# A change to a kernel

A Trainium2 kernel in raw Bass. Each change is traced through the code before it is run; then its result is given, and at the end why.

## The inputs

From the reference program:

~~~python
D_MODEL = 1024
BATCH = 1
SEQ = 256
DEPTH = 2
CHUNK = 64
HG_HEADS = 4
HG_DK = 128
HG_W = HG_HEADS * HG_DK
RET_HEADS = 4
RET_DK = 128
RET_DV = 256
RET_QK = RET_HEADS * RET_DK
RET_V = RET_HEADS * RET_DV
ML_HEADS = 4
ML_DK = 128
ML_DV = 256
ML_QK = ML_HEADS * ML_DK
ML_V = ML_HEADS * ML_DV
CONV_W = 4
D_FF = 4 * D_MODEL
EPS = 1e-6
GATE_CAP = 15.0
ROPE_BASE = 10000.0
N_EVEN = (DEPTH + 1) // 2
N_ODD = DEPTH // 2
EVEN_IN = 4 * HG_W + 2 * RET_QK + 2 * RET_V
EVEN_OUT = HG_W + RET_V
ODD_IN = 2 * ML_QK + 2 * ML_V + 2 * ML_HEADS
DEPTH_2 = 1
N_HEADS_ATTN = 8
HEAD_DIM = 64
ATTN_WIDTH = N_HEADS_ATTN * HEAD_DIM
MOBA_BLOCK = 256
MOBA_TOPK = 3
Q_CHUNK = 32
ROPE_THETA = 500000.0
ROT_DIM = HEAD_DIM // 4
CONV_WIDTH = 512
CONV_K = 3
N_BRANCH = 2
IN_COLS = 3 * ATTN_WIDTH + 3 * CONV_WIDTH + N_BRANCH * D_MODEL
N_GROUPS = 4
EXPERTS_PER_GROUP = 8
N_EXPERTS = N_GROUPS * EXPERTS_PER_GROUP
TOPK_IN_GROUP = 2
D_EXPERT = 512
MOE_BLOCK = 128
N_MOD = 6
def setup_inputs(seed=0):
    out = dict(first_inputs(seed))
    for name, value in second_inputs(seed + 1).items():
        if name != "x":
            out[name + "_2"] = value
    return out
def setup_inputs(seed=0):
    import zlib
    import numpy as np
    out = dict(_drawn_inputs(seed))
    spreads = {}
    factors = {'hg_lower_bound': 2.865,
     'od_conv_b': 6.742,
     'b_ada_2': 5.265,
     'g_norm1_2': 8.0,
     'g_norm2_2': 35.877,
     'g_q_2': 64.0,
     'g_k_2': 64.0,
     'conv_b_2': 64.0,
     'b_rg_2': 64.0,
     'b_re_2': 64.0,
     'w_pa_2': 3.709}
    for name, (base, spread) in spreads.items():
        noise = np.random.default_rng([zlib.crc32(name.encode()), seed]).standard_normal(out[name].shape)
        drawn = base * np.exp(spread * noise) if base else spread * noise
        out[name] = __import__('jax').numpy.asarray(drawn.astype(out[name].dtype))
    for name, factor in factors.items():
        out[name] = (out[name] * factor).astype(out[name].dtype)
    return out
~~~

## The kernel

This version passes the check below. Parts that the changes do not touch are left out, as marked.

~~~python
from contextlib import ExitStack
import numpy as np
import concourse.bass as bass
from concourse import mybir
F32 = mybir.dt.float32
ALU = mybir.AluOpType
ACT = mybir.ActivationFunctionType
AX = mybir.AxisListType
P = 128
T = 256
TT = T // P
D = 1024
KT = D // P
FF = 4096
EPS = 1e-6
NB = 512
# ... lines 17 to 21 left out
NE, NG, EG, DE = 32, 4, 8, 512
# ... lines 23 to 34 left out
B_MLP0 = B_EV_OUT + EV_OUT
B_OD_IN = B_MLP0 + MLP_B
B_OD_OUT = B_OD_IN + OD_IN
B_MLP1 = B_OD_OUT + OD_OUT
B_IN2 = B_MLP1 + MLP_B
B_PA = B_IN2 + 8
B_PB = B_IN2 + 10
B_IN2_AT = [B_IN2 + b for b in (0, 1, 2, 3, 4, 5, 6, 7, 9, 11)]
# ... lines 43 to 48 stand in the diff
C_PLACE = C_ONE + P
C_STEP = C_PLACE + 64
C_AHEAD = C_STEP + 8
C_TRI = C_AHEAD + 64
C_NEG = C_TRI + P
C_SEL = C_NEG + 3 * P
C_CS2 = C_SEL + 4 * P
C_KEEP = C_CS2 + 4 * 8
# ... lines 57 to 84 left out
QUADS = NE // GRP
# ... lines 86 to 121 left out
    half = 8
    inv = (500000.0 ** (-np.arange(0, 2 * half, 2, dtype=np.float32) / np.float32(2 * half))).astype(np.float32)
    ang = (pos[:, None] * inv[None, :]).astype(np.float32)
    for tt in range(TT):
# ... lines 126 to 147 left out
    for tt in range(TT):
# ... lines 149 to 151 left out
def block_program(nc, A, out):
    ctx = ExitStack()
    with ctx:
        sems = {}
        def sem(name):
            if name not in sems:
                sems[name] = ctx.enter_context(nc.semaphore(name))
            return sems[name]
# ... lines 160 to 163 left out
        X = sb("x_rows", P, TT, D)
        XA = sb("arena", P, TT * D + KT * T + AR_END)
        XH = XA[:, 0:TT * D + KT * T]
        XN = XH[:, 0:TT * D].rearrange("p (t n) -> p t n", t=TT)
        HT = XH[:, TT * D:TT * D + KT * T].rearrange("p (k t) -> p k t", k=KT)
# ... lines 169 to 173 left out
        CK = sb("constants", P, C_KEEP)
        GC = sb("g_cols", P, R_END)
        BC = sb("b_ada_cols", P, 48)
        MC = sb("mod_cols", P, 4, KT)
        GM = sb("gain_cols", P, 2, KT)
        ST = sb("stats", P, 256)
        HN = sb("head_gains", P, 128 + 256 + 256 + 128)
        RB = sb("router_bias", P, NG + NE)
        WR = sb("router_weights", P, KT, NG + NE)
        WG = sb("gate_weights", P, KT, 8)
        G4 = sb("gate_bias", 36, 4)
        PS = ctx.enter_context(nc.psum_tensor("PS", [P, 8, NB], F32))
# ... lines 186 to 239 left out
        AWH = [v.rearrange("p (k n) -> p k n", k=KT // ADA_PARTS)
# ... lines 241 to 280 left out
        MR = HT[:, 4:6, :].rearrange("p k t -> p (k t)")
        GY = PRF[:, 8 * K1:10 * K1].rearrange("p (t n) -> p t n", t=TT)
        YA1 = HT[:, 0:2, :].rearrange("p k t -> p (k t)")
        YSQ = [HT[:, 4:8, :].rearrange("p k t -> p (k t)"), PRF[:, 6 * K1:7 * K1]]
        CWC, SEL, RK = [HN[:, i * TT * NE:(i + 1) * TT * NE].rearrange("p (t e) -> p t e", t=TT) for i in range(3)]
        XG = X[:, 0, :].rearrange("p (k t) -> p k t", k=KT)
        SGU, HIDR = X[:, 1, 0:NB], X[:, 1, NB:D]
        HIDT = GA[:, 0, 0:NB].rearrange("p (k t) -> p k t", k=4)
        SWT = GA[:, 0, NB:NB + T]
        SEL1 = GA[:, 0, NB + T:D].rearrange("p (t e c) -> p t e c", t=TT, e=GRP)
# ... lines 291 to 296 stand in the diff
        ONE = CK[:, C_ONE:C_ONE + P]
        def colb(ap, n):
            return ap.unsqueeze(2).to_broadcast([P, ap.shape[1], n])
        def midb(ap, n):
            return ap.unsqueeze(1).to_broadcast([P, n, ap.shape[1]])
        def moe_slot(j):
            s = moe_block_slot(j)
            if s < WSLOTS:
# ... lines 305 to 326 left out
        def wn(s):
            return W[:, s, :].rearrange("p (k n) -> p k n", k=KT)
# ... lines 329 to 345 left out
        def small_loads(ld):
            ld("head_in", HN[:, 0:128], A["ev_hg_norm_g"][0].partition_broadcast(P))
            ld("head_in", HN[:, 128:384], A["ev_ret_norm_g"][0].partition_broadcast(P))
            ld("head_in", HN[:, 384:640], A["od_ml_norm_g"][0].partition_broadcast(P))
            ld("head_in", HN[:, 640:704], A["g_q_2"][0].partition_broadcast(P))
            ld("head_in", HN[:, 704:768], A["g_k_2"][0].partition_broadcast(P))
            ld("router_in", RB[:, 0:NG], A["b_rg_2"][0].partition_broadcast(P))
            ld("router_in", RB[:, NG:NG + NE], A["b_re_2"][0].partition_broadcast(P))
            ld("router_in", WR[:, :, 0:NG], A["w_rg_2"][0].rearrange("(p k) n -> p k n", p=P))
            ld("router_in", WR[:, :, NG:NG + NE], A["w_re_2"][0].rearrange("(p k) n -> p k n", p=P))
            ld("gate_in", WG[:, :, :], A["od_w_in"][0, :, 6 * NB:6 * NB + 8].rearrange("(k p) n -> p k n", p=P))
            ld("by_rows_in", BC[:, 24:40].rearrange("p (a k) -> p a k", a=2),
               A["b_ada_2"][0, 3 * D:5 * D].rearrange("(a p k) -> p a k", a=2, k=KT))
            ld("by_rows_in", BC[:, 40:48], A["g_norm2_2"][0].rearrange("(p k) -> p k", k=KT))
# ... lines 360 to 363 left out
        def _(sp):
            def load(b, src):
                s = slot_of(b)
                if b >= SLOTS:
                    sp.wait_ge(sem("block_used"), b - SLOTS + 1)
# ... lines 369 to 372 left out
            sp.dma_start(IDN, A["keep"][:, 0:P]).then_inc(sem("row0_in"), 16)
            sp.dma_start(X[:, 0, :], xv[:, 0, :]).then_inc(sem("x0_in"), 16)
            sp.dma_start(wn(0)[:, 0:4, :], first[:, 0:4, :]).then_inc(sem("first_low"), 16)
            sp.dma_start(X[:, 1, :], xv[:, 1, :]).then_inc(sem("x1_in"), 16)
            sp.dma_start(wn(0)[:, 4:8, :], first[:, 4:8, :]).then_inc(sem("slot0_full"), 16)
            def ld(name, dst, src):
                sp.dma_start(dst, src).then_inc(sem(name), 16)
# ... lines 380 to 401 left out
            def ada_load(l, i):
                n = ADA * ADA_PARTS * l + i
                if i >= len(AWH):
                    sp.wait_ge(sem("ada_free"), n - len(AWH) + 1)
                k = slice(i % ADA_PARTS * (KT // ADA_PARTS), (i % ADA_PARTS + 1) * (KT // ADA_PARTS))
                src = n_type(A["w_ada_2"][0], n // ADA_PARTS * NB)[:, k, :]
                sp.dma_start(AWH[i % len(AWH)], src).then_inc(sem(f"ada{i % len(AWH)}_full"), 16)
# ... lines 409 to 436 left out
            def slot_free(j, before):
                sp.wait_ge(sem("block_used"), before + (B_MOE + (j - NSLOT) // GRP * GRP + GRP))
            def last_load(x, half):
                e, at = NE - GRP + x, slice(half * NB, (half + 1) * NB)
                src = w2f[e * DE:(e + 1) * DE].rearrange("(p k) n -> p k n", p=P)
                dst = moe_slot(MOE_BLOCKS - GRP + x).rearrange("p (k n) -> p k n", k=4)
                sp.dma_start(dst[:, :, at], src[:, :, at]).then_inc(sem(f"last{half}_full"), 16)
            def round_loads(first, before, r):
                for j in range(first, NSLOT):
                    expert_load(j)
                for i, piece in enumerate(PIECES_OF_FIRST):
                    if i < 2:
                        sp.wait_ge(sem("first_rows"), 2 * r + 1 + i)
# ... lines 450 to 461 left out
            sp.wait_ge(sem("block_used"), B_PB + 1)
            expert_load(1)
            expert_load(2)
            sp.wait_ge(sem("block_used"), B_IN2_AT[9] + 1)
            expert_load(3)
            expert_load(4)
            sp.wait_ge(sem("part_sum"), len(SEVEN))
            expert_load(5)
            sp.wait_ge(sem("merged"), 2)
            expert_load(6)
            sp.wait_ge(sem("mg_T"), 3)
            expert_load(7)
# ... lines 474 to 480 stand in the diff
            sp.dma_start(EARLY_ROWS[1], early[:, 1, :]).then_inc(sem("early_full"), 16)
            sp.dma_start(PRF[:, 2 * BW:2 * BW + 2 * D].rearrange("p (k n) -> p k n", k=2), early[:, 2:4, :])\
              .then_inc(sem("early_full"), 16)
            round_loads(NSLOT, 0, 0)
            n_rounds = rounds(sp)
            with sp.If(n_rounds > 1):
                with sp.Fori(1, n_rounds) as r:
                    sp.wait_ge(sem("block_used"), r * MOE_BLOCKS + B_MOE)
                    round_loads(0, r * MOE_BLOCKS, r)
            out_v = out[0].rearrange("(t p) n -> p t n", p=P)
            for half in range(2):
                at = slice(half * NB, (half + 1) * NB)
                for tt in range(TT):
                    if half and tt:
                        sp.wait_ge(sem("x_final1"), 1)
                    else:
                        sp.wait_ge(sem("x_final0"), 2 * half + tt + 1)
                    sp.dma_start(out_v[:, tt, at], X[:, tt, at]).then_inc(sem("out_stored"), 16)
            sp.wait_ge(sem("out_stored"), 64)
        @block.gpsimd
        def _(pool):
            powers = [0]
            def power(a, b, n, name, count):
                powers[0] += 1
                pool.wait_ge(sem(name), count)
                nc.gpsimd.tensor_scalar(ST[:, a:b], ST[:, a:b], 1.0 / n, EPS, ALU.mult, ALU.add)\
                    .then_inc(sem("mean_ready"), 1)
                pool.wait_ge(sem("mean_ready"), powers[0])
                nc.gpsimd.tensor_tensor(ST[:, a:b], ST[:, a:b], ST[:, 192:192 + b - a], ALU.pow)\
                    .then_inc(sem("rstd_ready"), 1)
            def mean_power(at, other, name, count):
                powers[0] += 1
                pool.wait_ge(sem(name), count)
# ... lines 514 to 516 left out
                pool.wait_ge(sem("mean_ready"), powers[0])
                nc.gpsimd.tensor_tensor(ST[:, at:at + 1], ST[:, at:at + 1], ST[:, 192:193], ALU.pow)\
                    .then_inc(sem("rstd_ready"), 1)
# ... lines 520 to 527 left out
            def gains(r, name, count):
                pool.wait_ge(sem(name), count)
# ... lines 530 to 532 left out
            nc.gpsimd.memset(HT[:, 0, :], 1.0).then_inc(sem("filled"), 1)
# ... lines 534 to 547 left out
            for tt in range(TT):
                cos = midb(MX[:, M_CS + tt * 64:M_CS + tt * 64 + 64], 8)
                sin = midb(MX[:, M_CS + 128 + tt * 64:M_CS + 128 + tt * 64 + 64], 8)
# ... lines 551 to 557 left out
            pool.sem_inc(sem("rope_done"), 1)
# ... lines 559 to 562 left out
            gains(1, "res_done", 1)
            seam_powers(2)
            for tt in range(TT):
                power(16 + 4 * tt, 20 + 4 * tt, RV_D, "mix_sq", tt + 3)
            gains(2, "mix_T", 10)
            seam_powers(3)
            gains(3, "res_done", 3)
            seam_powers(4)
# ... lines 571 to 576 stand in the diff
            def quad(bank, srcs):
                for j, s in enumerate(srcs):
                    last = nc.tensor.transpose(PS[:, bank, j * P:(j + 1) * P], s, IDN)
                return last
            def tile_transposes(n, tt):
                for half in range(2):
                    pe.wait_ge(sem("xn_ready"), 4 * n + 2 * tt + half + 1)
                    quad(4 + 2 * tt + half, [XN[:, tt, (4 * half + j) * P:(4 * half + j + 1) * P] for j in range(4)])\
                        .then_inc(sem("xT_ready"), 1)
            def keep_warm(bank, n):
                for _ in range(n):
                    mm(PS[:, bank, :], IDN, CK[:, 0:NB], start=True, stop=True)
            def open_rows(tt, halves=(0, 1)):
                for half in halves:
                    mm(PS[:, 2 * tt + half, :], IDN, X[:, tt, half * NB:(half + 1) * NB],
                       start=True, stop=False, skip_group_check=True)
            def columns_ready(norm, tt, k):
                if norm >= 4:
                    pe.wait_ge(sem(("hT_ready", "hT_high")[k // 4]),
                               (20, 0)[k // 4] + 8 * (norm - 4) + 4 * tt + k % 4 + 1)
                elif k in ((0, 2, 4), (0, 4))[tt]:
                    pe.wait_ge(sem("hT_ready"), 5 * norm + (k // 2 + 1, k // 4 + 4)[tt])
            proj_n = [0]
            def proj_block(b, norm=None, behind=None):
# ... lines 601 to 607 left out
                for tt in range(TT):
                    for k in range(KT):
                        if norm is not None:
                            columns_ready(norm, tt, k)
                        if norm is not None and tt == 0 and k == (6 if norm else 5):
                            tile_transposes(norm, 1)
                        if n == 0 and tt == 0 and k == 4:
                            pe.wait_ge(sem("slot0_full"), 16)
                        last = mm(PS[:, 2 * (n % 2) + tt, :], HT[:, k, tt * P:(tt + 1) * P], wn(s)[:, k, :],
                                  start=(k == 0), stop=(k == KT - 1))
# ... lines 618 to 621 left out
            def first_cols(b, norm):
# ... lines 623 to 628 left out
                for tt in range(TT):
                    for j in range(4):
                        if tt == 0 and j == 3:
                            tile_transposes(norm, 1)
                        for k in range(KT):
                            if j == 0:
                                columns_ready(norm, tt, k)
# ... lines 636 to 638 left out
                            last = mm(PS[:, 2 * (n % 2) + j // 2, at:at + P], wn(s)[:, k, j * P:(j + 1) * P],
# ... lines 640 to 643 left out
            def seven_block(b, behind_first=None, ahead_of_last=None):
# ... lines 645 to 651 left out
                def product(at, lhs, rhs, first):
                    for k in range(4):
                        last = mm(at, lhs[:, k, :], rhs[:, k, :], start=(first and k == 0), stop=(k == 3),
                                  skip_group_check=not first)
# ... lines 656 to 660 left out
                product(x, HT[:, 0:4, 0:P], b11, True).then_inc(sem("proj_part"), 1)
# ... lines 662 to 671 left out
                product(z, HT[:, 4:8, 0:P], b21, True).then_inc(sem("proj_part"), 1)
# ... lines 673 to 676 left out
                product(x, HT[:, 4:8, P:T], t4, False).then_inc(sem("block_used"), 1)
                proj_n[0] += 1
            def seven_cols(b, ahead_of_last=None):
# ... lines 680 to 696 left out
                product(x, b11, HT[:, 0:4, 0:P], True).then_inc(sem("proj_part"), 1)
# ... lines 698 to 705 left out
                product(z, b21, HT[:, 4:8, 0:P], True).then_inc(sem("proj_part"), 1)
# ... lines 707 to 710 left out
                product(x, t4, HT[:, 4:8, P:T], False).then_inc(sem("block_used"), 1)
                proj_n[0] += 1
            def seven_out(b, lhs):
# ... lines 714 to 718 left out
                def product(at, rows, cols, first):
                    for k in range(2):
                        last = mm(at, rows[:, k, :], cols[:, k, :], start=(first and k == 0), stop=(k == 1),
                                  skip_group_check=not first)
# ... lines 723 to 757 left out
            def row_modulation(l, j):
                if j == 0:
                    pe.wait_ge(sem("y_rows"), 3 * l + 2)
                mm(PS[:, 2 + j, :], ONE, AC[:, 4 + j, :], start=True, stop=True).then_inc(sem("mod_rows"), 1)
            def out_block(b, lhs, k0, first, last_k, tile1=(), between=None):
# ... lines 763 to 773 left out
                for name, count in tile1:
                    pe.wait_ge(sem(name), count)
# ... lines 776 to 793 left out
            nc.tensor.transpose(PS[:, 0, 0:8], ROWS[0:8, 0:P], IDN[0:8, 0:8]).then_inc(sem("cols_ready"), 1)
# ... lines 795 to 908 left out
            def seven_up(l, g):
# ... lines 910 to 926 left out
                product(x, b11, HT[:, 0:4, 0:P], True).then_inc(sem("proj_part"), 1)
# ... lines 928 to 937 left out
                product(z, b21, HT[:, 4:8, 0:P], True).then_inc(sem("proj_part"), 1)
                pe.wait_ge(sem("part_read"), 4 * m + 4)
                pe.wait_ge(sem("col_sums"), 3 * m + 3)
                product(x, t4, HT[:, 4:8, P:T], False).then_inc(sem("block_used"), 1)
# ... lines 942 to 1040 left out
            for q in range(4):
                tt, half = q // 2, q % 2
                quad(4 + q, [PR[:, tt, (4 * half + j) * P:(4 * half + j + 1) * P] for j in range(4)])\
# ... lines 1044 to 1046 left out
            def logits(h):
# ... lines 1048 to 1051 left out
                mm(PS[:, bank, 0:P], T2[pr, h // 2, 0:P], T2[pr, 4 + h // 2, 0:P], start=True, stop=True)
                mm(PS[:, bank, P:3 * P], T2[pr, h // 2, P:T], T2[pr, 4 + h // 2, 0:T], start=True, stop=True)\
# ... lines 1054 to 1060 left out
            for q in range(6):
                if q >= 4:
                    pe.wait_ge(sem("at_pT"), q - 3)
                quad(4 + q % 4, [flat[:, 4 * q + j, :] for j in range(4)]).then_inc(sem("at_pT_raw"), 1)
            seven_block(B_IN2_AT[6])
            pe.wait_ge(sem("at_pT"), 6)
            for tt in range(TT):
                for h in range(AH):
                    o = PS[:, 6 + tt, h * AD:(h + 1) * AD]
                    v = slice(1024 + h * AD, 1024 + (h + 1) * AD)
                    for st in range(tt + 1):
                        last = mm(o, APT[:, 3 * h + tt + st, :], PR[:, st, v], start=(st == 0), stop=(st == tt))
            last.then_inc(sem("mix_out"), 1)
            pe.wait_ge(sem("u_ready"), 1)
            for tt in range(TT):
                quad(4 + tt, [PR[:, tt, 1536 + j * P:1536 + (j + 1) * P] for j in range(4)])\
# ... lines 1077 to 1080 left out
            for tt in range(TT):
                quad(4 + tt, [YA[:, tt, j * P:(j + 1) * P] for j in range(4)]).then_inc(sem("ya_T_raw"), 1)
            for tt in range(TT):
                quad(6 + tt, [PR[:, tt, 2048 + j * P:2048 + (j + 1) * P] for j in range(4)])\
# ... lines 1085 to 1089 left out
            seven_out(B_PB, YBT)
            def merged_T(half):
                pe.wait_ge(sem("merged"), half + 1)
                for tt in range(TT):
                    c = 3072 + half * NB
                    quad(4 + 2 * tt + half, [PR[:, tt, c + j * P:c + (j + 1) * P] for j in range(4)])\
                        .then_inc(sem("mg_T_raw"), 1)
# ... lines 1097 to 1125 stand in the diff
                          **when)
            counted(PS[:, 4, 0:P], CK[:, C_CAU:C_CAU + P], 0, start=True, stop=True)
            counted(PS[:, 4, P:2 * P], ONE, 0, start=True, stop=False)
            counted(PS[:, 4, P:2 * P], CK[:, C_CAU:C_CAU + P], 1, start=False, stop=True)\
                .then_inc(sem("places_raw"), 1)
            counted(PS[:, 5, 0:P], ONE, 0, start=True, stop=False)
            counted(PS[:, 5, 0:P], ONE, 1, start=False, stop=True).then_inc(sem("places_raw"), 1)
            mm(PS[:, 7, 0:P], IDN, CK[:, 0:P], start=True, stop=True)
            def gather(dts=range(KT)):
                for dt in dts:
                    for tt in range(TT):
                        last = mm(PS[:, 6 + dt // 4, (dt % 4) * P:(dt % 4 + 1) * P], XN[:, tt, dt * P:(dt + 1) * P],
# ... lines 1138 to 1140 left out
            def scatter(half, last_quad=False, at=slice(0, NB), done=True):
                for tt in range(TT):
                    last = mm(PS[:, 2 * tt + half, at], SWT[:, tt * P:(tt + 1) * P],
                              YSB[:, half * NB:(half + 1) * NB][:, at],
                              start=False, stop=last_quad, skip_group_check=True)
                    if last_quad and done:
                        last.then_inc(sem(("moe_half0", "moe_right0", "moe_half0", "moe_right1")[2 * tt + half]), 1)
            def quad_of_experts(q, r, first_round):
# ... lines 1149 to 1159 left out
                for kind in range(2):
# ... lines 1161 to 1163 left out
                    for k in range(KT):
                        if kind == 0:
                            pe.wait_ge(sem(("ex_xg0", "ex_xg1")[k // 4]), 4 * n + k % 4 + 1)
                        for x in range(GRP):
                            w = moe_slot(q * QB + kind * GRP + x).rearrange("p (k n) -> p k n", k=KT)
                            last = mm(PS[CAP * x:CAP * (x + 1), 4 + kind, :], XG[:, k, CAP * x:CAP * (x + 1)],
                                      w[:, k, :], start=(k == 0), stop=(k == KT - 1), tile_position=(0, CAP * x))
                        if q == 0 and kind == 0 and k in (1, 3):
                            last.then_inc(sem("first_rows"), 1)
                        if q == 0 and kind == 0 and k == 1:
                            gather(range(5, KT))
# ... lines 1175 to 1181 left out
                for j in range(4):
                    last = nc.tensor.transpose(PS[:, 4, j * P:(j + 1) * P], HIDR[:, j * P:(j + 1) * P], IDN)
                last.then_inc(sem("ex_T"), 1)
                pe.wait_ge(sem("ex_weights"), n + 1)
                for tt in range(TT):
                    last = nc.tensor.transpose(PS[:, 5, tt * P:(tt + 1) * P],
                                               SELW[:, tt, :, :].rearrange("p e c -> p (e c)"), IDN)
# ... lines 1189 to 1195 left out
                for half in range(2):
                    if last_quad:
                        if half:
# ... lines 1199 to 1201 left out
                            keep_warm(4, 1)
# ... lines 1203 to 1206 left out
                    for bank, col, width in parts:
                        for kk in range(4):
                            for x in range(GRP):
# ... lines 1210 to 1212 left out
                                last = mm(PS[CAP * x:CAP * (x + 1), bank, 0:width],
                                          HIDT[:, kk, CAP * x:CAP * (x + 1)],
                                          w[:, half * NB + col:half * NB + col + width], start=(kk == 0),
                                          stop=(kk == 3), tile_position=(0, CAP * x))
                        if bank == 7 and last_quad:
                            last.then_inc(sem("ex_quarter"), 1)
                    if half == 0:
# ... lines 1220 to 1225 stand in the diff
                    quad_of_experts(q, r, first_round)
                pe.wait_ge(sem("ex_y1"), (r + 1) * (QUADS + 1) - 1)
                scatter(1, True, slice(0, T), done=False)
                pe.wait_ge(sem("ex_y1"), (r + 1) * (QUADS + 1))
                scatter(1, True, slice(T, NB))
            expert_round(0, True)
            n_rounds = rounds(pe)
# ... lines 1233 to 1236 left out
        def _(act):
            a = nc.scalar.activation
            chain = [0]
            def link(ins):
                chain[0] += 1
                ins.then_inc(sem("act_step"), 1)
                act.wait_ge(sem("act_step"), chain[0])
            n_proj = [0]
            def evac(cols, func, scale=1.0):
# ... lines 1246 to 1248 left out
                a(PR[:, :, cols:cols + NB], src, func, scale=scale).then_inc(sem("proj_taken"), 1)
# ... lines 1250 to 1262 left out
            def part(b, i):
# ... lines 1264 to 1267 left out
                a(part_rows(b)[:, at:at + T], src, ACT.Copy).then_inc(sem("part_read"), 1)
# ... lines 1269 to 1271 left out
            def out_part(b, i):
                m = SEVEN.index(b)
                act.wait_ge(sem("proj_part"), 5 * m + i + 1)
                a(out_parts()[(0, 2, 1, 3)[i]], PS[:, 6 if i == 1 else 4, :], ACT.Copy).then_inc(sem("part_read"), 1)
            def finish(b, cols, func=ACT.Copy, scale=1.0):
# ... lines 1277 to 1279 left out
                last = a(PR[:, 1, cols:cols + T], PS[:, 2 * (n % 2), 0:T], func, scale=scale)
                if func != ACT.Copy or scale != 1.0:
                    top, low = PR[:, 0, cols:cols + NB], PR[:, 1, cols + T:cols + NB]
                    a(top, top, func, scale=scale)
                    last = a(low, low, func, scale=scale)
# ... lines 1285 to 1302 left out
            def stream_square(n, i):
                tt, at, to = PIECES[i]
                act.wait_ge(sem("x_new"), 3 * (n - 1) + i + 1)
                a(XN[:, tt, at], X[:, tt, at], ACT.Square, scale=D ** -0.5, accum_out=ST[:, to:to + 1])\
                    .then_inc(sem("x_sq"), 1)
            nc.scalar.dma_start(ROWS[0:8, 0:P], ROW_LOADS[0][2]).then_inc(sem("row0_in"), 16)
            act.wait_ge(sem("x0_in"), 16)
            a(XN[:, 0, :], X[:, 0, :], ACT.Square, scale=D ** -0.5, accum_out=ST[:, 0:1]).then_inc(sem("x_sq"), 1)
            act.wait_ge(sem("cols_ready"), 1)
            a(GC[:, 0:8], PS[:, 0, 0:8], ACT.Copy).then_inc(sem("cols_taken"), 1)
# ... lines 1313 to 1337 left out
            a(BC[:, 0:24], PS[:, 5, 0:24], ACT.Copy).then_inc(sem("cols_taken"), 1)
# ... lines 1339 to 1372 left out
            a(S01, PS[:, 4, :].rearrange("p (h t) -> p h t", h=4), ACT.Copy).then_inc(sem("hg_s01"), 1)
# ... lines 1374 to 1380 left out
            for q in range(4):
                tt, half = q // 2, q % 2
                act.wait_ge(sem("ret_T_raw"), q + 1)
                a(RT[:, 4 * half:4 * half + 4, tt * P:(tt + 1) * P],
                  PS[:, 4 + half, :].rearrange("p (h t) -> p h t", h=4), ACT.Copy).then_inc(sem("ret_T"), 1)
            parts(B_EV_IN + 9)
            finish(B_EV_IN + 9, 9 * NB, ACT.Silu)
            def high_half(n, tt):
                act.wait_ge(sem("gm_ready"), n - 3)
                act.wait_ge(sem("xT_ready"), 4 * n + 2 * tt + 2)
                for k in range(4, KT):
                    a(HT[:, k, tt * P:(tt + 1) * P], PS[:, 5 + 2 * tt, (k - 4) * P:(k - 3) * P],
                      ACT.Identity, bias=MC[:, 2 * (n - 4), k:k + 1], scale=GM[:, n - 4, k:k + 1])\
                        .then_inc(sem("hT_high"), 1)
            def shifted_norm(n):
                for tt in range(TT):
                    high_half(n, tt)
            n_mix = [0]
            def mix_evac(quads):
                for bank, tt, _, tile0 in quads:
                    n_mix[0] += 1
                    act.wait_ge(sem("mix_T_raw"), n_mix[0])
                    a(YT[:, tile0:tile0 + 4, tt * P:(tt + 1) * P],
                      PS[:, bank, :].rearrange("p (h t) -> p h t", h=4), ACT.Copy).then_inc(sem("mix_T"), 1)
# ... lines 1405 to 1407 left out
            def mlp(l, base):
# ... lines 1409 to 1432 left out
                sums, rows = PS[:, 7, :], MR
                if l:
                    sums = sums.rearrange("q (p k) -> q k p", k=KT)
                    rows = rows.rearrange("q (k p) -> q k p", k=KT)
                a(rows, sums, ACT.Copy).then_inc(sem("mod_step"), 1)
                act.wait_ge(sem("y_part"), 6 * l + 1)
                a(YA1, PS[:, 0, :], ACT.Copy).then_inc(sem("y_p1"), 1)
            def mixer_square(n):
                act.wait_ge(sem("y_done"), n)
                a(XN[:, 0, :].rearrange("p (a b) -> p a b", a=2), PS[:, 0:2, :], ACT.Square,
                  scale=D ** -0.5, accum_out=ST[:, 2:3]).then_inc(sem("y_sq"), 1)
# ... lines 1444 to 1477 left out
            a(GR[:, 0, :], PS[0:4, 7, 0:T], ACT.Tanh, bias=G4[0:4, 2:3], scale=1.0 / GCAP).then_inc(sem("g_tanh"), 1)
            act.wait_ge(sem("g_tanh"), 2)
            act.sem_inc(sem("gates_taken"), 1)
# ... lines 1481 to 1489 left out
            a(GR[:, 6, :], GR[:, 5, :], ACT.Exp, scale=-1.0).then_inc(sem("gates_done"), 1)
# ... lines 1491 to 1496 left out
            a(HBW, HBW, ACT.Exp, scale=-1.0).then_inc(sem("wexp"), 1)
# ... lines 1498 to 1528 left out
            for q in range(4):
                tt, half = q // 2, q % 2
                act.wait_ge(sem("qk_T_raw"), q + 1)
                a(T2[:, 4 * half:4 * half + 4, tt * P:(tt + 1) * P],
                  PS[:, 4 + q, :].rearrange("p (h t) -> p h t", h=4), ACT.Copy).then_inc(sem("qk_T"), 1)
# ... lines 1534 to 1536 left out
            def logit_exps(h):
                a(AS[:, h, 0:P], AS[:, h, 0:P], ACT.Exp, bias=ST[:, 32 + h:33 + h], scale=AD ** -0.5,
                  accum_out=ST[:, 48 + h:49 + h]).then_inc(sem("at_exp"), 1)
                a(AS[:, h, P:3 * P], AS[:, h, P:3 * P], ACT.Exp, bias=ST[:, 40 + h:41 + h], scale=AD ** -0.5,
# ... lines 1541 to 1554 left out
            for q in range(6):
                act.wait_ge(sem("at_pT_raw"), q + 1)
                a(APT[:, 4 * q:4 * q + 4, :], PS[:, 4 + q % 4, :].rearrange("p (h t) -> p h t", h=4), ACT.Copy)\
                    .then_inc(sem("at_pT"), 1)
            parts(IN[6])
            for tt in range(TT):
                act.wait_ge(sem("u_T_raw"), tt + 1)
                a(UTv[:, :, 2 + tt * P:2 + (tt + 1) * P], PS[:, 4 + tt, :].rearrange("p (h t) -> p h t", h=4),
                  ACT.Copy).then_inc(sem("u_T"), 1)
# ... lines 1564 to 1568 left out
            for tt in range(TT):
                act.wait_ge(sem("ya_T_raw"), tt + 1)
                a(YAT[:, :, tt * P:(tt + 1) * P], PS[:, 4 + tt, :].rearrange("p (h t) -> p h t", h=4), ACT.Copy)\
                    .then_inc(sem("ya_T"), 1)
            for tt in range(TT):
                act.wait_ge(sem("u_T_raw"), tt + 3)
                a(BGT[:, :, tt * P:(tt + 1) * P], PS[:, 6 + tt, :].rearrange("p (h t) -> p h t", h=4), ACT.Copy)\
# ... lines 1576 to 1583 left out
            out_part(B_PB, 2)
            out_part(B_PB, 3)
            parts(IN[9])
            for half in range(2):
                if half:
                    finish(IN[9], 9 * NB, ACT.Sigmoid)
                for tt in range(TT):
                    act.wait_ge(sem("mg_T_raw"), 2 * half + tt + 1)
# ... lines 1592 to 1600 stand in the diff
                    a(XG[:, k, :], PS[:, 6, k * P:(k + 1) * P], ACT.Identity, bias=MC[:, 2, k:k + 1],
                      scale=GM[:, 1, k:k + 1]).then_inc(sem("ex_xg0"), 1)
            def quad_of_experts(n, last_quad):
                act.wait_ge(sem("block_used"), n * QB + (B_MOE + GRP))
                a(SGU, PS[:, 4, :], ACT.Silu).then_inc(sem("ex_silu"), 1)
                act.wait_ge(sem("ex_T"), n + 1)
                a(HIDT, PS[:, 4, :].rearrange("p (k t) -> p k t", k=4), ACT.Copy).then_inc(sem("ex_hT"), 1)
                if not last_quad:
# ... lines 1609 to 1625 left out
            for tt in range(TT):
                a(X[:, tt, 0:NB], PS[:, 2 * tt, :], ACT.Copy).then_inc(sem("x_final0"), 1)
            act.wait_ge(sem("moe_right0"), n_rounds)
            a(X[:, 0, NB:D], PS[:, 1, :], ACT.Copy).then_inc(sem("x_final0"), 1)
        @block.vector
        def _(dve):
            v = nc.vector
            chain = [0]
            def link(ins):
                chain[0] += 1
                ins.then_inc(sem("dve_step"), 1)
                dve.wait_ge(sem("dve_step"), chain[0])
            def tell(ins, name, value):
                ins.then_inc(sem(name), 1)
                dve.wait_ge(sem(name), value)
            rstd_n = [0]
            def rstd():
                rstd_n[0] += 1
                dve.wait_ge(sem("rstd_ready"), rstd_n[0])
            norm_n = [0]
            def scaled_by_rows(tt):
                rstd()
                rows = X[:, tt, :].rearrange("t (p k) -> t k p", k=KT)
                for half in range(2):
                    v.tensor_scalar(XN[:, tt, half * NB:(half + 1) * NB].rearrange("t (k p) -> t k p", k=4),
                                    rows[:, 4 * half:4 * half + 4, :], ST[:, tt:tt + 1], None, ALU.mult)\
                        .then_inc(sem("xn_ready"), 1)
            def scaled_rows(tt):
                rstd()
                for at in (slice(0, NB), slice(NB, D)):
                    v.tensor_scalar(XN[:, tt, at], X[:, tt, at], ST[:, tt:tt + 1], None, ALU.mult)\
                        .then_inc(sem("xn_ready"), 1)
            def transposed(tt, gain, shift=None):
                n = norm_n[0]
                if n < 2 and tt == 0:
                    dve.wait_ge(sem("cols_taken"), n + 1)
                for half in range(2):
                    q = 2 * tt + half
                    dst = HT[:, 4 * half:4 * half + 4, tt * P:(tt + 1) * P]
                    src = PS[:, 4 + q, :].rearrange("p (k t) -> p k t", k=4)
                    if shift is None:
                        dve.wait_ge(sem("xT_ready"), 4 * n + q + 1)
                        if q == 0:
                            v.tensor_tensor(dst[:, 0:2, :], src[:, 0:2, :], colb(gain[:, 0:2], P), ALU.mult)\
                                .then_inc(sem("hT_ready"), 1)
                            v.tensor_tensor(dst[:, 2:4, :], src[:, 2:4, :], colb(gain[:, 2:4], P), ALU.mult)\
                                .then_inc(sem("hT_ready"), 1)
                        else:
                            v.tensor_tensor(dst, src, colb(gain[:, 4 * half:4 * half + 4], P), ALU.mult)\
                                .then_inc(sem("hT_ready"), 1)
                    elif half == 0:
                        dve.wait_ge(sem("xT_ready"), 4 * n + q + 1)
                        for j in range(4):
                            v.tensor_scalar(dst[:, j, :], src[:, j, :], gain[:, j:j + 1], shift[:, j:j + 1],
                                            ALU.mult, ALU.add).then_inc(sem("hT_ready"), 1)
                if tt:
                    norm_n[0] += 1
            LEFT, RIGHT = slice(0, NB), slice(NB, D)
            def scaled(r, tt, at, count):
                if r % 2:
                    link(v.tensor_tensor(GY[:, tt, at], XN[:, tt, at], GB[:, at], ALU.mult))
                else:
                    dve.wait_ge(sem("y_sq"), 3 * r + count)
# ... lines 1689 to 1693 left out
            def second_added(r):
# ... lines 1695 to 1697 left out
                dve.sem_inc(sem("res_done"), 1)
# ... lines 1699 to 1710 left out
            def row_halves(b):
                a11, a12, a21, a22 = HT[:, 0:4, 0:P], HT[:, 4:8, 0:P], HT[:, 0:4, P:T], HT[:, 4:8, P:T]
                s1, s2, s3, s4 = row_sums(b)
                if b < B_IN2:
                    dve.wait_ge(sem("hT_ready"), 5 * norm_n[0])
                else:
                    dve.wait_ge(sem("hT_ready"), 20 + 4 * TT)
                    dve.wait_ge(sem("hT_high"), 4 * TT)
# ... lines 1719 to 1787 left out
            def head_norm(src, sq, groups, width, g, gate, tmp, name, value, gate_at=None):
                v.tensor_reduce(ST[:, 16:16 + groups], sq, AX.X, ALU.add).then_inc(sem("sums_ready"), 1)
# ... lines 1790 to 1798 left out
                dve.sem_inc(sem(name), 1)
# ... lines 1800 to 1957 left out
            def ada_sums(l, i):
# ... lines 1959 to 1967 left out
                dve.sem_inc(sem("ada_free"), 1)
# ... lines 1969 to 2058 left out
            dve.sem_inc(sem("conv_done"), 1)
# ... lines 2060 to 2068 left out
            dve.sem_inc(sem("wexp_in"), 1)
# ... lines 2070 to 2141 left out
            dve.sem_inc(sem("qk_ready"), 1)
# ... lines 2143 to 2149 left out
            for h in range(AH):
# ... lines 2151 to 2153 left out
                if h % 4 == 3:
                    hs = slice(h - 3, h + 1)
                    top = ST[:, 32:48].rearrange("p (a h) -> p a h", a=2)[:, :, hs]
                    link(v.tensor_reduce(top[:, 0, :], AS[:, hs, 0:P], AX.X, ALU.max))
                    link(v.tensor_reduce(top[:, 1, :], AS[:, hs, P:3 * P], AX.X, ALU.max))
                    tell(v.tensor_scalar(top, top, -(AD ** -0.5), None, ALU.mult), "at_max", h // 4 + 1)
# ... lines 2160 to 2164 left out
            tell(v.tensor_tensor(PR[:, :, 1536:2048], PR[:, :, 1536:2048], PR[:, :, 2560:3072], ALU.mult),
# ... lines 2166 to 2172 left out
            tell(v.tensor_tensor(YA.rearrange("p t (h d) -> p (t h) d", h=AH),
                                 PS[:, 6:8, :].rearrange("p b (h d) -> p (b h) d", h=AH),
                                 colb(ST[:, 48:64], AD), ALU.mult), "ya_ready", 1)
# ... lines 2176 to 2200 left out
            dve.sem_inc(sem("pa_taken"), 1)
# ... lines 2202 to 2208 left out
            for half in range(2):
                if half:
                    part_sums(IN[9], 9 * NB)
                dve.wait_ge(sem("proj_taken"), E0 + 9 + half)
                for tt in range(TT):
                    link(v.tensor_tensor(gb[half][:, tt, :], gb[half][:, tt, :], sums[half][tt], ALU.mult))
                tell(v.tensor_tensor(ga[half], ga[half], gb[half], ALU.add), "merged", half + 1)
            def gated_residual(i, tt, at, name, count):
                dve.wait_ge(sem(name), count)
# ... lines 2218 to 2236 stand in the diff
                at += 128
                flat = scratch[:, at:at + a * b * c]
                if c == 1:
                    return flat.rearrange("p (a b) -> p a b", a=a)
                return flat.rearrange("p (a b c) -> p a b c", a=a, b=b)
            def ranks(x, width, at):
                other = x.unsqueeze(2).to_broadcast([P, TT, width, width])
                own = x.unsqueeze(3).to_broadcast([P, TT, width, width])
                ahead = CK[:, C_AHEAD:C_AHEAD + 64].rearrange("p (a b) -> p a b", a=8)[:, 0:width, 0:width]
# ... lines 2246 to 2249 left out
                link(v.tensor_reduce(rank, by, AX.X, ALU.add))
                return rank
            hg = st(0, TT, NG)
            link(v.tensor_scalar(hg, ranks(gl, NG, 16), 0.5, None, ALU.is_lt))
            sel = st(64, TT, EG, NG)
            link(v.tensor_tensor(sel, el.rearrange("p t g e -> p t e g"),
                                 hg.unsqueeze(2).to_broadcast([P, TT, EG, NG]), ALU.mult))
            le = st(128, TT, EG)
            link(v.tensor_reduce(le, sel, AX.X, ALU.add))
# ... lines 2259 to 2261 left out
            def by_expert(x):
                return x.unsqueeze(2).to_broadcast([P, TT, NG, EG])
            of_group = hg.unsqueeze(3).to_broadcast([P, TT, NG, EG])
            def table(t):
                return t.rearrange("p t (g e) -> p t g e", g=NG)
            tell(v.tensor_tensor(table(SEL), of_group, by_expert(both), ALU.mult), "chosen", 1)
            link(v.tensor_reduce(ST[:, 64:66], gl, AX.X, ALU.max))
            tell(v.tensor_tensor(ST[:, 72:80].rearrange("p (t g) -> p t g", t=TT), gl, colb(ST[:, 64:66], NG),
                                 ALU.subtract), "r_rows", 1)
            PLACE = CK[:, C_PLACE:C_PLACE + CAP].unsqueeze(1).unsqueeze(1).to_broadcast([P, TT, GRP, CAP])
# ... lines 2272 to 2276 left out
            link(v.tensor_tensor(RK, PS[:, 4, 0:2 * P].rearrange("p (t e) -> p t e", t=TT)[:, :, 0:NE], SEL, ALU.mult))
            places(0)
            dve.wait_ge(sem("places_raw"), 2)
            link(v.tensor_reduce(ST[:, 0:1], PS[:, 5, 0:NE], AX.X, ALU.max))
            link(v.tensor_reduce(ST[:, 66:68], le, AX.X, ALU.max))
            link(v.tensor_scalar(h1, rank, 0.5, None, ALU.is_lt))
            link(v.scalar_tensor_tensor(le, h1, -BIG, le, ALU.mult, ALU.add))
            link(v.tensor_reduce(ST[:, 68:70], le, AX.X, ALU.max))
            tell(v.tensor_tensor(ST[:, 96:98], ST[:, 68:70], ST[:, 66:68], ALU.subtract), "r_rows", 2)
            link(v.tensor_tensor(h2, both, h1, ALU.subtract))
            def take_gather(n):
                dve.wait_ge(sem("ex_gather"), n * 2 + 2)
                for k in range(4):
                    v.tensor_scalar(XG[:, 4 + k, :], PS[:, 7, k * P:(k + 1) * P], GM[:, 1, 4 + k:5 + k],
                                    MC[:, 2, 4 + k:5 + k], ALU.mult, ALU.add).then_inc(sem("ex_xg1"), 1)
            take_gather(0)
            dve.wait_ge(sem("r_exp"), 2)
            link(v.tensor_reduce(ST[:, 100:102], ST[:, 80:88].rearrange("p (t g) -> p t g", t=TT), AX.X, ALU.add))
# ... lines 2295 to 2336 left out
            dve.sem_inc(sem("rounds"), 1)
# ... lines 2338 to 2351 left out
            v.tensor_copy(X[:, 1, NB:D], PS[:, 3, :]).then_inc(sem("x_final1"), 1)
# ... lines 2353 to 2371 left out
~~~

## The check

Each version is built for the chip and then run in the instruction-level simulator with its race detector on. The run must end, and the outputs must be finite and agree with the reference within bounds. A version can fail by a data race, a semaphore race, a deadlock, NaN or inf, wrong values, a read of memory that it has not written, or a refusal by the build. The simulator fills memory that was never written with NaN and refuses most reads of bytes that still belong to an earlier tile.

## Change 1, to the kernel above

~~~diff
--- before.py
+++ after.py
@@ -43,6 +43,7 @@
 B_WO = B_IN2 + IN2 + PA + PB
 B_MOE = B_WO + WO
 ADA = 6
+RSTD_OF_LAST_NORM = 26
 C_ID = 0
 C_CAU = C_ID + P
 C_ONE = C_CAU + P
@@ -291,6 +292,7 @@
         SELW = HN[:, 512:768].rearrange("p (t e c) -> p t e c", t=TT, e=GRP)
         YSB = PRF[:, 2 * BW:2 * BW + D]
         EARLY_ROWS = {1: CK[:, C_TRI:C_TRI + D], 2: YSB, 3: PRF[:, 2 * BW + D:2 * BW + 2 * D]}
+        SHIFT = HN[:, 512:512 + NG + NE]
         RNDS = sb_i("rounds", P, 1)
         CS = ST[:, 104:112]
         IDN = CK[:, C_ID:C_ID + P]
@@ -474,7 +476,7 @@
             for c in range(2):
                 sp.wait_ge(sem("block_used"), B_WO + c + 1)
                 expert_load(8 + c)
-            sp.wait_ge(sem("router_raw"), 1)
+            sp.wait_ge(sem("router_raw"), 3)
             expert_load(10)
             sp.wait_ge(sem("mg_T"), 4)
             early = w2f[(GRP - 1) * DE:GRP * DE].rearrange("(p k) n -> p k n", p=P)
@@ -571,6 +573,7 @@
             for tt in range(TT):
                 power(128 + 16 * tt, 144 + 16 * tt, AD, "sums_ready", 3 + tt)
             norm_powers(5)
+            assert powers[0] == RSTD_OF_LAST_NORM
         @block.tensor
         def _(pe):
             mm = nc.tensor.matmul
@@ -1097,29 +1100,36 @@
             seven_block(B_IN2_AT[9], ahead_of_last=lambda: merged_T(0))
             for half in range(2):
                 pe.wait_ge(sem("mg_T"), 2 * half + 1)
+                if half:
+                    pe.wait_ge(sem("router_folded"), 1)
+                    mm(PS[:, 4, 0:NG + NE], ONE, SHIFT, start=True, stop=True).then_inc(sem("router_raw"), 1)
                 out_block(B_WO + half, MT, 4 * half, half == 0, half == 1,
                           tile1=[("mg_T", 2 * half + 2), ("proj_taken", E0 + IN2)],
                           between=None if half else lambda: merged_T(1))
+            def row_transposes(tt, half):
+                rows = X[:, tt, :].rearrange("t (p k) -> t k p", k=KT)
+                quad(4 + 2 * tt + half, [rows[:, 4 * half + j, :] for j in range(4)]).then_inc(sem("xT_ready"), 1)
             def router(tt):
-                for i, k in enumerate((0, 4, 1, 5, 2, 6, 3, 7)):
-                    columns_ready(5, tt, k)
-                    last = mm(PS[:, 2, tt * 64:tt * 64 + NG + NE], HT[:, k, tt * P:(tt + 1) * P], WR[:, k, :],
-                              start=(i == 0), stop=(i == KT - 1), skip_group_check=True)
-                return last
-            tile_transposes(5, 0)
+                for k in range(KT):
+                    if k % 4 == 0:
+                        pe.wait_ge(sem(("hT_high", "hT_ready")[tt]), (9, 29)[tt] + k // 4)
+                    last = mm(PS[:, 4 + tt, 0:NG + NE], HT[:, k, tt * P:(tt + 1) * P], WR[:, k, :],
+                              start=(k == 0), stop=(k == KT - 1))
+                last.then_inc(sem("router_raw"), 1)
+            pe.wait_ge(sem("router_folded"), 2)
             pe.wait_ge(sem("x_new"), 13)
-            open_rows(0)
-            pe.wait_ge(sem("router_in"), 64)
+            row_transposes(0, 0)
+            row_transposes(0, 1)
             pe.wait_ge(sem("x_new"), 14)
+            row_transposes(1, 0)
+            open_rows(0, (0,))
+            pe.wait_ge(sem("x_new"), 15)
+            row_transposes(1, 1)
             router(0)
-            tile_transposes(5, 1)
-            router(1).then_inc(sem("router_raw"), 1)
-            pe.wait_ge(sem("x_new"), 15)
-            open_rows(1, (1,))
-            pe.wait_ge(sem("router_taken"), 1)
-            open_rows(1, (0,))
-            keep_warm(5, 1)
-            mm(PS[:, 5, 0:384], IDN, CK[:, 0:384], start=True, stop=True)
+            router(1)
+            open_rows(0, (1,))
+            open_rows(1)
+            keep_warm(6, 2)
             pe.wait_ge(sem("chosen"), 1)
             def counted(at, lhs, tt, **when):
                 return mm(at.rearrange("p (a e) -> p a e", e=NE), lhs, SEL[:, tt, :].unsqueeze(1).to_broadcast([P, 4, NE]),
@@ -1220,6 +1230,7 @@
                         last.then_inc(sem("ex_y_raw"), 1)
                 last.then_inc(sem("block_used"), GRP)
             def expert_round(r, first_round):
+                pe.wait_ge(sem("xn_ready"), 24)
                 pe.wait_ge(sem("ex_places"), r * QUADS + 1)
                 gather(range(5))
                 for q in range(QUADS):
@@ -1592,9 +1603,18 @@
                     a(MT[:, 4 * half:4 * half + 4, tt * P:(tt + 1) * P],
                       PS[:, 4 + 2 * tt + half, :].rearrange("p (h t) -> p h t", h=4), ACT.Copy)\
                         .then_inc(sem("mg_T"), 1)
-            for i in range(3):
-                stream_square(5, i)
-            shifted_norm(5)
+            stream_square(5, 0)
+            stream_square(5, 1)
+            for half in range(2):
+                act.wait_ge(sem("xT_ready"), 21 + half)
+                a(HT[:, 4 * half:4 * half + 4, 0:P], PS[:, 4 + half, :].rearrange("p (k t) -> p k t", k=4), ACT.Copy)\
+                    .then_inc(sem("hT_high"), 1)
+            stream_square(5, 2)
+            act.wait_ge(sem("rstd_ready"), RSTD_OF_LAST_NORM)
+            rows = X[:, 1, :].rearrange("t (p k) -> t k p", k=KT)
+            for half in range(2):
+                a(XN[:, 1, half * NB:(half + 1) * NB].rearrange("t (k p) -> t k p", k=4),
+                  rows[:, 4 * half:4 * half + 4, :], ACT.Copy, scale=ST[:, 1:2]).then_inc(sem("xn_ready"), 1)
             def take_gather(n):
                 act.wait_ge(sem("ex_gather"), n * 2 + 1)
                 for k in range(4):
@@ -2218,19 +2238,30 @@
                 y = PS[:, 2 * tt:2 * tt + 2, :].rearrange("p a b -> p (a b)")[:, at]
                 link(v.tensor_tensor(XN[:, tt, at], y, GA[:, 0, at], ALU.mult))
                 tell(v.tensor_tensor(X[:, tt, at], X[:, tt, at], XN[:, tt, at], ALU.add), "x_new", 13 + i)
+            scratch = HN[:, 192:768]
+            dve.wait_ge(sem("router_in"), 64)
+            shifted = scratch[:, 0:KT * (NG + NE)].rearrange("p (k n) -> p k n", k=KT)
+            link(v.tensor_tensor(shifted, WR[:, :, :], colb(MC[:, 2, :], NG + NE), ALU.mult))
+            tell(v.tensor_reduce(SHIFT, shifted.rearrange("p k n -> p n k"), AX.X, ALU.add), "router_folded", 1)
+            v.tensor_tensor(WR[:, :, :], WR[:, :, :], colb(GM[:, 1, :], NG + NE), ALU.mult)
+            dve.wait_ge(sem("router_raw"), 1)
+            tell(v.tensor_tensor(RB[:, :], RB[:, :], PS[:, 4, 0:NG + NE], ALU.add), "router_folded", 2)
             gated_residual(0, 0, slice(0, D), "y_done", 5)
             gated_residual(1, 1, LEFT, "y_done", 6)
             scaled_by_rows(0)
             gated_residual(2, 1, RIGHT, "block_used", B_WO + WO)
-            transposed(0, GM[:, 1, :], MC[:, 2, :])
-            scaled_by_rows(1)
-            transposed(1, GM[:, 1, :], MC[:, 2, :])
-            dve.wait_ge(sem("router_raw"), 1)
-            scratch = HN[:, 192:768]
+            for half in range(2):
+                dve.wait_ge(sem("xT_ready"), 23 + half)
+                v.tensor_copy(HT[:, 4 * half:4 * half + 4, P:T],
+                              PS[:, 6 + half, :].rearrange("p (k t) -> p k t", k=4)).then_inc(sem("hT_ready"), 1)
             L = scratch[:, 0:TT * (NG + NE)].rearrange("p (t n) -> p t n", t=TT)
-            link(v.tensor_tensor(L, PS[:, 2, 0:128].rearrange("p (t n) -> p t n", t=2)[:, :, 0:NG + NE],
-                                 midb(RB[:, :], TT), ALU.add))
-            dve.sem_inc(sem("router_taken"), 1)
+            for tt in range(TT):
+                if tt:
+                    rstd()
+                dve.wait_ge(sem("router_raw"), tt + 2)
+                last = v.scalar_tensor_tensor(L[:, tt, :], PS[:, 4 + tt, 0:NG + NE], ST[:, tt:tt + 1], RB[:, :],
+                                              ALU.mult, ALU.add)
+            link(last)
             gl = L[:, :, 0:NG]
             el = L[:, :, NG:NG + NE].rearrange("p t (g e) -> p t g e", g=NG)
             def st(at, a, b, c=1):
~~~

### Trace

1. The hunks, in diff order.
- The constant RSTD_OF_LAST_NORM = 26 is added.
- SHIFT is a new view, HN columns 512 to 552.
- SP waits for `router_raw` 3 instead of 1 before `expert_load(10)`.
- Pool asserts `powers[0] == RSTD_OF_LAST_NORM`.
- PE adds a 40-column product of ONE and SHIFT into bank 4 before the second out_block. It transposes raw X into banks 4 to 7 and puts the router in banks 4 and 5. The order of `open_rows` and the warm-up bank change.
- `expert_round` gains a wait for `xn_ready` 24.
- ACT copies banks 4 and 5 to HT tile 0 and scales XN tile 1.
- DVE folds shift and gain into RB and WR, copies banks 6 and 7 to HT tile 1, and forms L with a scalar_tensor_tensor per tile.

2. Is the algebra the same? The old row was h = x·rstd·GM + MC, then h·WR + RB. The new one is rstd·(x·(GM·WR)) + (RB + sum of MC·WR). SHIFT sums over k on each partition, and the product with ONE adds the partitions and repeats the sum on each row. WR is loaded with "(p k) n -> p k n", so slice k on partition p is column 8p + k. `rows = X[:, tt, :].rearrange("t (p k) -> t k p", k=KT)` selects that same column. The algebra agrees.

3. Fold buffers. `scratch` starts at 192, so `shifted` is HN 192 to 512 (8·40 = 320 columns). SHIFT at 512 to 552 does not overlap it. The selection tables take 3·64 = 192 columns, ending at 192. L takes HN 192 to 272, after `shifted` is dead. SELW at 512 to 768 overlaps SHIFT. PE's read of SHIFT ends with `router_raw` 1, for which DVE waits before it goes on, so a DVE write of SELW is ordered behind it.

4. Who guards WR and RB? The four router loads give 64 on `router_in`, and DVE waits for that before it reads. PE's own wait is gone, but `pe.wait_ge(sem("router_folded"), 2)` follows DVE's. The WR multiply has no increment of its own. It stands on DVE before the RB add that raises `router_folded` to 2, and the DVE queue is strict FIFO with a drain between operations. The two instructions write different buffers, and the printed `finish` on ACT likewise signals only its last instruction. No specific hazard comes from it here.

5. Can the fold deadlock? DVE reaches `router_folded` 1 after `merged` 2 without needing the second out_block. PE waits for it only at half = 1, after `merged_T(1)` was issued inside the first out_block. DVE then waits for `router_raw` 1, which PE posts right after that wait. The chain ends.

6. Bank 4 at the shift product: `merged_T(0)` used banks 4 and 6, and `merged_T(1)` banks 5 and 7. The wait for `mg_T` 3 covers ACT's read of bank 4. DVE's read of the product precedes `router_folded` 2, and PE waits for that before `row_transposes(0, 0)` writes bank 4. Closed.

7. Semaphore counts. Five earlier norms leave `xT_ready` at 20. The new transposes give 21, 22, 23, 24. ACT waits for 21 and 22, DVE for 23 and 24. `hT_high` stands at 8 after norm 4, so ACT makes 9 and 10, which router(0) awaits. `hT_ready` is 20 + 8 = 28, so DVE makes 29 and 30, which router(1) awaits. `xn_ready` is 20, plus two from DVE and two from ACT, 24. All match.

8. The number 26 cannot be rebuilt, because several bodies that raise `powers` are left out. DVE still calls `rstd()` twice in this norm. No failure is read from the unseen count.

9. Now X itself. `gated_residual(0, 0, slice(0, D), ...)` posts `x_new` 13 with tile 0 whole. `gated_residual(1, 1, LEFT, ...)` posts 14 with tile 1 columns 0 to 511 finished. `gated_residual(2, 1, RIGHT, ...)` posts 15 with columns 512 to 1023.

10. For tile 0, PE waits for 13 and then transposes both groups. The whole row is final. Closed by that wait.

11. For tile 1, PE does this:
`pe.wait_ge(sem("x_new"), 14)`
`row_transposes(1, 0)`
`open_rows(0, (0,))`
`pe.wait_ge(sem("x_new"), 15)`
`row_transposes(1, 1)`
Does half = 0 read only the left half? The slices are `rows[:, 4 * half + j, :]` with j from 0 to 3. For j = 0 they are columns 0, 8, 16, and on to 8·127 = 1016. For j = 3 they run from 3 to 1019. Partitions p from 64 to 127 give columns 512 to 1019, inside RIGHT. Here `half` splits k, not the contiguous column range.

12. Does anything else order that read with the RIGHT write? After posting 14, DVE runs `scaled_by_rows(0)` (waiting on rstd), then the RIGHT residual, gated by `block_used` B_WO + WO. That count comes from PE's out_block, earlier on PE than the transposes, so it does not hold DVE until the transposes have read. DVE never waits for `xT_ready` 23 before it writes `X[:, tt, at]`. PE does not wait for 15. The read of X[:, 1, RIGHT] and DVE's read-modify-write of it are unordered. The previous code transposed XN tile 1, written by `scaled_by_rows(1)` after the third residual, under an `xn_ready` wait. Both the buffer and that wait are gone.

13. Consequence beyond the race: if PE goes first, HT k 0 to 3 hold the old residual in half their channels for tile 1, and the router logits become wrong.

14. Remaining places. XN tile 1: ACT's squares write it after 14 and 15, and ACT's scaled write follows rstd 26, so the order is on ACT with a wait between. The gather's read of XN is closed by `xn_ready` 24. Router banks 4 and 5: `hT_high` 9 and 10 come after ACT's reads. Warm-up bank 6: router(1) waited for `hT_ready` 29, after DVE's read. `open_rows(1)` on banks 2 and 3 comes after `x_new` 15. The scalar_tensor_tensor has one PSUM tensor input, which VectorE allows: the Trainium skill's PSUM page limits it to at most one.

15. Weighing: the missing order in steps 11 and 12 holds on every schedule, since no semaphore path joins the two accesses. The race detector should report tile 1 of X, PE transpose against DVE residual, before any output comparison. Wrong values are only the follow-on, and no build refusal is visible. The forecast is a data race.

Verdict before the run: it fails with a data race (chance of passing: 4 in 100).

### Result

The version failed with a data race.

~~~text
RaceCondition: Single-core race (core 0)
WRITE(x_rows) without proper synchronization with prior op READ(x_rows) which is PE instruction #2521, but this WRITE is only synchronized with PE instructions through #2512.
Prior Instruction I-4025 :  PE Matmult wait:S[x_new]>=14 out=[dt.float32@PS_set+3072:[[4096, 128], [1, 128]]] in=[dt.float32@constants_set:[[1576, 128], [1, 128]], dt.float32@x_rows_set+1024:[[2048, 128], [8, 128]]] start_tensor_calc=True stop_tensor_calc=True is_transpose=True tile_size=(128, 128) tile_position=(0, 0) 
Current Instruction I-9582 : DVE TensorTensor wait:S[dve_step]>=454 out=[dt.float32@x_rows_set+1536:[[2048, 128], [1, 512]]] in=[dt.float32@x_rows_set+1536:[[2048, 128], [1, 512]], dt.float32@arena_set+1536:[[18688, 128], [1, 512]]] op=AluOpType.add  update:S[x_new]++1
~~~

## Trying a fix

Steps 11 and 12 found this fault. I-4025 is a transpose of `row_transposes(1, 0)`, reading x_rows+1024 at step 8 under `x_new` 14. I-9582 is the DVE residual add at x_rows+1536, whose completion raises `x_new`. The read needs `x_new` 15.

~~~diff
--- before.py
+++ after.py
@@ -1121,8 +1121,7 @@
             row_transposes(0, 0)
             row_transposes(0, 1)
-            pe.wait_ge(sem("x_new"), 14)
-            row_transposes(1, 0)
             open_rows(0, (0,))
             pe.wait_ge(sem("x_new"), 15)
+            row_transposes(1, 0)
             row_transposes(1, 1)
             router(0)
~~~

Both tile 1 transposes now follow `x_new` 15, when every column of X tile 1 is final. `open_rows(0, (0,))` needs only tile 0, covered by `x_new` 13. The third residual needs the finished out_block and an rstd fed by tile 0, so no cycle appears. Semaphore counts stay as they were. The remaining risk is a fault in the later router, ACT scaling or gather that the race hid; the printed waits appear to close those. Chance of passing: 88 in 100.

The patched version passed the check.

The run confirms the added order for the checker; the patched version was not run on a chip. The patch cures the fault: both groups of tile 1 now follow `x_new` 15, which each needs because its stride spans LEFT and RIGHT. It gives up only the early start of `row_transposes(1, 0)`, which was never safe. Placing `open_rows(0, (0,))` ahead of the wait was not tested alone.

## Why change 1 failed

Overlapping accesses on two engines, at least one of them a write, need a semaphore path, and a count covers only the pieces written before it was posted. The Trainium skill's architecture page says the engines run in parallel and synchronize only through semaphores, so a chip could transpose the old residual and route tile 1 from wrong logits (not run). Before the change, PE transposed XN under `xn_ready`, and `scaled_by_rows(1)` wrote it after the third residual.

The trace in hindsight. The forecast was right, and steps 11 and 12 decided it. The counts of step 7 hold when recounted. The width of 40 in steps 1 and 3 is false: `NG + NE` is 4 + 32 = 36. So the product has 36 columns, SHIFT is HN 512 to 548, `shifted` is 192 to 480 (8·36 = 288 columns) and L is 192 to 264. The conclusion that `shifted` and SHIFT do not overlap stands. Step 8 left the 26 open because its terms are left out; the failing version was built and simulated with `assert powers[0] == RSTD_OF_LAST_NORM` in it, so the assert held and the count is 26. Step 4 closed the WR multiply, which has no increment of its own, by queue order; the patched version keeps those lines and passed, which supports that closing for the checker and not for a chip.

To carry over. When a transpose is moved from a finished copy to a buffer still written in column pieces, expand the strided view into real columns and check that the awaited count covers every piece it touches.
